# A change to a kernel

A Trainium2 kernel in raw Bass. Each change is traced through the code before it is run; then its result is given, and at the end why.

## The inputs

From the reference program:

~~~python
D_MODEL = 1024
BATCH = 1
SEQ = 512
DEPTH = 1
GRID_W = 64
CTX_LEN = 256
MIX_WIDTH = D_MODEL // 2
HEAD_DIM = 64
GQA_HEADS = MIX_WIDTH // HEAD_DIM
GQA_KV_HEADS = GQA_HEADS // 4
NA_HEADS = MIX_WIDTH // HEAD_DIM
NA_WIN_ROWS = 8
NA_WIN_COLS = 16
FOURIER_WIDTH = MIX_WIDTH
FOURIER_GROUPS = 4
FOURIER_GROUP_DIM = FOURIER_WIDTH // FOURIER_GROUPS
CONV_WIDTH = MIX_WIDTH
CONV_KERNEL = 31
N_BRANCHES = 4
N_EXPERTS = 16
N_EXPERT_GROUPS = 4
EXPERTS_PER_GROUP = N_EXPERTS // N_EXPERT_GROUPS
TOP_K = 2
EXPERT_FF = D_MODEL // 2
Q_BLOCK = 128
ROPE_THETA = 10000.0
EPS = 1e-6
ATTN_SCALE = HEAD_DIM ** -0.5
GQA_Q_WIDTH = GQA_HEADS * HEAD_DIM
GQA_KV_WIDTH = GQA_KV_HEADS * HEAD_DIM
NA_WIDTH = NA_HEADS * HEAD_DIM
PROJ_SIZES = (GQA_Q_WIDTH, GQA_KV_WIDTH, GQA_KV_WIDTH, NA_WIDTH, NA_WIDTH, NA_WIDTH,
              FOURIER_WIDTH, 2 * CONV_WIDTH, N_BRANCHES * D_MODEL)
PROJ_SPLITS = tuple(int(v) for v in np.cumsum(PROJ_SIZES)[:-1])
DEPTH_2 = 2
RET_HEADS = 4
def setup_inputs(seed=0):
    out = dict(first_inputs(seed))
    for name, value in second_inputs(seed + 1).items():
        if name != "x":
            out[name + "_2"] = value
    return out
def setup_inputs(seed=0):
    import zlib
    import numpy as np
    out = dict(_drawn_inputs(seed))
    spreads = {}
    factors = {'norm1_g': 3.274,
     'q_norm_g': 8.0,
     'k_norm_g': 8.0,
     'na_rpb': 8.0,
     'conv_b': 3.572,
     'conv_norm_g': 5.69,
     'attn_norm_w_2': 2.677,
     'ret_norm_w_2': 6.888,
     'dsa_kv_norm_w_2': 8.0,
     'final_norm_w_2': 2.669}
    for name, (base, spread) in spreads.items():
        noise = np.random.default_rng([zlib.crc32(name.encode()), seed]).standard_normal(out[name].shape)
        drawn = base * np.exp(spread * noise) if base else spread * noise
        out[name] = jnp.asarray(drawn.astype(out[name].dtype))
    for name, factor in factors.items():
        out[name] = (out[name] * factor).astype(out[name].dtype)
    return out
~~~

## The kernel

This version passes the check below. Parts that the changes do not touch are left out, as marked.

~~~python
from contextlib import ExitStack
import concourse.bass as bass
from concourse import mybir
import numpy as np
F32 = mybir.dt.float32
F32R = mybir.dt.float32r
I32 = mybir.dt.int32
ALU = mybir.AluOpType
ACT = mybir.ActivationFunctionType
AX = mybir.AxisListType
P = 128
D = 1024
S = 512
C = 256
HD = 64
NK = D // P
NT = S // P
NC = C // P
UN = 512
UK = UN // P
# ... lines 21 to 27 left out
NEXP = 16
FF = 4096
NHEADS = 16
KEYS = S + C
# ... lines 32 to 48 left out
    def at(self, name, k=1):
        v = self.n.get(name, 0) + k
        for i, adds in self.frames:
            if adds.get(name, 0):
                v = i * adds[name] + v
        return v
    def next(self, name, k=1):
        v = self.at(name, k)
        self.skip(name, k)
        return v
    def skip(self, name, k=1):
        self.n[name] = self.n.get(name, 0) + k
# ... lines 61 to 63 left out
        before = dict(self.n)
# ... lines 65 to 68 left out
        got = {s: v - before.get(s, 0) for s, v in self.n.items() if v != before.get(s, 0)}
# ... lines 70 to 92 left out
def program(nc, t, out, turns, only_first=False):
    ctx = ExitStack()
    with ctx:
        def sb(name, shape, dt=F32):
            return ctx.enter_context(nc.sbuf_tensor(name, shape, dt))
        def flat(ap):
            return ap.rearrange("p a b -> p (a b)")
        sems = Sems(nc, ctx)
        X = sb("X", [P, NT, D])
# ... lines 102 to 107 left out
        ST = [sb(f"ST{i}", [P, UK, S]) for i in range(2)]
        G = sb("G", [P, NK, S])
        Z = sb("Z", [P, 4, S + 2 * PADT])
        F = sb("F", [P, 2, 512])
        AT = sb("AT", [P, 3 * KEYS])
# ... lines 113 to 116 left out
        VT = sb("VT", [P, V_ALL])
        MODP = sb("MODP", [P, 52, 2])
        MOD = MODP[:, 4:52, :]
        CF = sb("CF", [P, 2, NK, 2])
# ... lines 121 to 123 left out
        IDN = sb("IDN", [P, P])
# ... lines 125 to 131 left out
        SM = sb("SM", [P, 4, 32])
        MXA, MXB, NM, DEN, RD = (sb(n, [P, 2]) for n in ("MXA", "MXB", "NM", "DEN", "RD"))
# ... lines 134 to 137 left out
        BKP = ctx.enter_context(nc.psum_tensor("BKP", [P, 2048], F32))
        BK = [BKP[:, i * 512:(i + 1) * 512] for i in range(4)]
        SC = ctx.enter_context(nc.psum_tensor("SCP", [P, 1024], F32))
        TP = ctx.enter_context(nc.psum_tensor("TPP", [P, 1024], F32))
        FOU = [SC[:, :], BKP[:, 0:1024]]
        OB = [BK[0][:, 0:HD], BK[1][:, 0:HD]]
        OT = [BK[0][s * HD:(s + 1) * HD, :] for s in range(2)]
        SCS = [SC[:, :], BKP[:, 1024:2048]]
# ... lines 146 to 157 left out
        CTX = [flat(ST[i][:])[:, 0:D] for i in range(2)]
# ... lines 159 to 162 left out
        STB = [ST[0][:], ST[1][:], XN[:, :, 256:768]]
        RPR = G[:, 4:8, :]
        OBR = [TP[:, 0:HD], TP[:, 512:512 + HD]]
        PR = [AT[:, b * KEYS:(b + 1) * KEYS] for b in range(2)]
        SB = [AT[:, 2 * KEYS:3 * KEYS], flat(W[1][:, 2:4, :])[:, 0:KEYS]]
        PTB_1 = [(W[0][:], W[1][:, 0:2, :]), (BV[:, 0:4, :], BV[:, 4:6, :])]
        PT2 = [W[0][:], XN[:, :, 256:768]]
# ... lines 170 to 175 stand in the diff
        WOH = [[aH[:], aL[:], aH[:], WH[l][:]] for l in range(2)]
        WOL = [[WL[l][:], WL[1 - l][:], WL[l][:], aL[:]] for l in range(2)]
        TB = [TP[:, 0:512], TP[:, 512:1024], SC[:, 0:512], SC[:, 512:1024]]
        YF = F[:, 0, :]
        QX = [flat(WH[s][:])[:, 0:S] for s in range(2)]
        KX = [flat(WH[s][:])[:, S:S + KEYS] for s in range(2)]
        KL = [flat(WH[s][:])[:, S + KEYS:S + 2 * KEYS] for s in range(2)]
        MW = [W[0][:], W[1][:], G[:, 4:8, :], AT[:, 0:UK * UN].rearrange("p (k n) -> p k n", k=UK),
              BV[:, 0:4, :], BV[:, 4:8, :]]
        SQUARED = [flat(ST[0][:])[:, D:2 * D], flat(ST[1][:])[:, D:2 * D], SC[:, :], BKP[:, D:2 * D]]
# ... lines 186 to 201 left out
        CVM, CVR, CVW = AT[:, 0:512], AT[:, 512:1024], AT[:, 1152:1664]
# ... lines 203 to 211 left out
        CU, CT = G[:, 0:4, :], G[:, 4:8, :]
# ... lines 213 to 220 left out
        IX = [SEL[:, tt, 0:(tt + 1) * P] for tt in range(NT)]
# ... lines 222 to 237 left out
        YT = [XN[:, 2 + b, :] for b in range(2)]
# ... lines 239 to 256 left out
        def _(sp):
# ... lines 258 to 358 left out
            def gate_unit(u, col):
                load(gblk(GWS[u]), t["w_in"][0][:, bass.ds(col, 256)].rearrange("(k p) c -> p k c", p=P), f"side_landed{u}")
# ... lines 361 to 364 left out
            def heads(count, base, nk, bias=None, before=None, gates=None, first=True, next_bias=None):
# ... lines 366 to 369 left out
                def values(h, s):
                    load(VS[s][:, 0:nk // P, :], pick(v_d, h)[0:nk, :].rearrange("(t p) d -> p t d", p=P), f"head_landed{s}")
                if first:
                    for s in range(2):
                        if before:
                            before(s)
                        qk(base + s, s)
                    for s in range(2):
# ... lines 378 to 384 stand in the diff
                    for s in range(2):
                        sp.wait_ge(sems["head_lo"], T.next("head_lo"))
# ... lines 387 to 390 left out
                    for s in range(2):
                        if bias is None:
                            T.skip("head_nm", NT)
                        else:
# ... lines 395 to 401 stand in the diff
                if gates is not None and base == 0:
                    for u in range(2):
                        next_gates(u, gates + 2048 + 256 * u)
# ... lines 405 to 411 stand in the diff
                        sp.wait_ge(sems["head_lo"], T.next("head_lo"))
                        sp.sem_inc(sems["paused"], 1)
                        qk(base + count + s, s)
# ... lines 415 to 421 stand in the diff
                if h < 2:
                    for b in range(2):
# ... lines 424 to 439 left out
            def mixed_heads(wo):
# ... lines 441 to 444 left out
                def values(h, s):
                    load(VS[s][:, 0:NT, :], pick(v_d, h)[0:S, :].rearrange("(t p) d -> p t d", p=P), f"head_landed{s}")
# ... lines 447 to 458 left out
                def later(i):
# ... lines 460 to 465 left out
                    for s in range(2):
                        sp.wait_ge(sems["head_o"], T.next("head_o"))
# ... lines 468 to 478 left out
                sp.wait_ge(sems["head_o"], T.next("head_o", 2))
# ... lines 480 to 486 left out
            def na_bias(h, s):
# ... lines 488 to 522 left out
            def experts_weights():
                first = T.at("w_lo", 1)
                T.skip("w_lo", NUNIT)
                expert = {}
                for m, (n, p) in enumerate(UNITS):
                    own = n if p < 4 else n - 1
                    sp.wait_ge(sems["w_lo"], first + m - (0 if m < 2 else 2))
# ... lines 530 to 553 left out
            def layer(l):
# ... lines 555 to 563 left out
                load(KNW, t["dsa_kv_norm_w_2"][bass.ds(l, 1), :].to_broadcast([P, P]), "lay_landed")
                load(RNW[:], t["ret_norm_w_2"].rearrange("l h d -> l (h d)")[bass.ds(l, 1), :].to_broadcast([P, 256]), "lay_landed")
# ... lines 566 to 577 left out
                def chunk(c):
                    blk(pick(t["w_up_2"], l), c * UN)
                    for hf in range(2):
                        unit(t["w_down_2"][bass.ds(l, 1), bass.ds(c * UN, UN), hf * UN:(hf + 1) * UN]
# ... lines 582 to 588 stand in the diff
                load(GF, row(t["final_norm_w_2"], D), "gf_landed")
            for i in range(NT):
                sp.wait_ge(sems["out_ready"], T.next("out_ready"))
# ... lines 592 to 594 left out
        def _(pool):
# ... lines 596 to 630 left out
            for jb in range(4 * NK):
                pool.wait_ge(sems["gt_ev"], jb + 2)
# ... lines 633 to 676 left out
        def _(pe):
# ... lines 678 to 707 left out
            def down(paired=False):
# ... lines 709 to 711 left out
                def part(j, ks):
                    for k in ks:
# ... lines 714 to 718 left out
                        mm = pe.matmul(BK[j], aL[:, k, cols], WH[s][:, k, :], start=False, stop=k == UK - 1,
                                       skip_group_check=True)
# ... lines 721 to 749 left out
            def normed_blk(form="F", n=UN):
                def turned(k):
                    for i in range(NT):
                        mm = pe.transpose(TB[k % 4][:, i * P:(i + 1) * P], XN[:, i, k * P:(k + 1) * P], IDN[:])
                    mm.then_inc(sems["norm_tr"], 1)
# ... lines 755 to 800 left out
            def x_turned(k0):
                def go(j):
                    k = k0 + j
                    if k >= 2:
                        pe.wait_ge(sems["norm_free"], T.next("norm_free"))
                    for i in range(NT):
                        c0 = (k % 2) * 512 + i * P
                        mm = pe.transpose(TP[:, c0:c0 + P], XN[:, i, k * P:(k + 1) * P], IDN[:])
                    mm.then_inc(sems["norm_tr"], 1)
# ... lines 810 to 828 left out
            def late_sums(first):
                for i in range(first, first + 4):
                    pe.wait_ge(sems["mod_lo"], 2 * NMOD + 2 * (i + 1))
                    for j in range(4):
                        c = 512 + (i * 4 + j) * 4
                        mm = pe.matmul(TP[:, c:c + 4], LSUM[i][:, j * P:(j + 1) * P], ONES, start=True, stop=True,
                                       skip_group_check=True)
# ... lines 836 to 865 left out
            def gates(n):
                u, j, half = n // 4, n % 4 // 2, n % 2
# ... lines 868 to 870 left out
                if half == 0:
                    pe.wait_ge(sems["gt_ev"], T.next("gt_ev"))
                for k in range(half * UK, half * UK + UK):
                    for a, (wp, ap) in enumerate(((wh, hH), (wl, hH), (wh, hL))):
                        mm = pe.matmul(BK[1][:, :], wp[:, k, j * P:(j + 1) * P], ap[:, k, :], start=k == 0 and a == 0,
                                       stop=k == NK - 1 and a == 2, skip_group_check=True)
                if half == 1:
                    mm.then_inc(sems["side_mm"], 1)
            def attend(count, loads, keys, PTB, read, beside=None):
                chunks = lambda n: range(0, keys(n % NT), 512)
                def scores(n):
# ... lines 882 to 884 left out
                    nk = keys(tt)
                    for c0 in range(0, nk, 512):
                        c1 = min(nk, c0 + 512)
                        dst = SCS[n % 2][:, c0:c1]
                        pe.matmul(dst, QX[s][:, tt * P:(tt + 1) * P], KX[s][:, c0:c1], start=True, stop=False,
                                  skip_group_check=True)
                        mm = pe.matmul(dst, QX[s][:, tt * P:(tt + 1) * P], KL[s][:, c0:c1], start=False, stop=True,
# ... lines 892 to 914 stand in the diff
                        if n + 2 < 2 * NT or not last:
                            pe.wait_ge(sems[read], T.next(read))
                            scores(n + 2)
                        else:
                            T.skip(read)
                        if beside:
# ... lines 921 to 927 stand in the diff
                T.skip("head_ptc:full", 2)
                scores(0)
                scores(1)
                body(True, False)
                pe.sem_inc(sems["paused"], 1)
                if count > 4:
                    T.loop(count // 2 - 2, lambda i: body(False, False))
# ... lines 935 to 945 stand in the diff
                    s, tt = (n // NT) % 2, n % NT
                    if tt == 0:
                        pe.wait_ge(sems["head_lo"], T.next("head_lo"))
                    dst, qx = SC2[n % 2][:, 0:(tt + 1) * P], QX[s ^ l][:, tt * P:(tt + 1) * P]
                    pe.matmul(dst, qx, KX[s ^ l][:, 0:(tt + 1) * P], start=True, stop=False, skip_group_check=True)
                    pe.matmul(dst, qx, KL[s ^ l][:, 0:(tt + 1) * P], start=False, stop=True,
                              skip_group_check=True).then_inc(sems["head_s"], 1)
                def turned(n):
                    pe.wait_ge(sems["head_exp"], T.next("head_exp"))
                    pe.wait_ge(sems["head_ptc"], T.next("head_ptc:free"))
                    for kt in range(n % NT + 1):
                        c0 = n % 2 * 512 + kt * P
                        mm = pe.transpose(TP[:, c0:c0 + P], PR[n % 2][:, kt * P:(kt + 1) * P], IDN[:])
                    mm.then_inc(sems["head_pt"], 1)
                def values(s, free=True):
                    pe.wait_ge(sems["head_ptc"], T.next("head_ptc:full", NT))
                    if s == 0 and free:
                        pe.wait_ge(sems["head_y"], T.next("head_y"))
                    pe.wait_ge(sems[f"head_landed{s}"], T.next(f"head_landed{s}", 16))
                    rows = slice(s * HD, (s + 1) * HD)
                    for kt in range(NT):
                        mm = pe.matmul(OT2[rows, kt * P:S], VS[s][:, kt, :], PT2[s][:, kt, kt * P:S], start=kt == 0,
                                  stop=kt == NT - 1, skip_group_check=True)
                    if s == 1:
                        pe.wait_ge(sems["head_rd"], T.next("head_rd", 2))
                        for tt in range(NT):
                            mm = pe.matmul(RD2[:, tt * P:(tt + 1) * P], RDW[tt // 2][:, tt % 2, :, :].rearrange("p s c -> p (s c)"), IDN[:],
                                           start=True, stop=True, skip_group_check=True)
                    mm.then_inc(sems["head_o"], 1)
# ... lines 975 to 1005 left out
                def body(i):
                    first, last = i == 0, i == 5
                    for n in range(2 * NT):
                        if n + 2 < 2 * NT or not last:
                            pe.wait_ge(sems["head_nm"], T.next("head_nm"))
# ... lines 1011 to 1019 left out
                pe.sem_inc(sems["head_o"], 2)
# ... lines 1021 to 1038 left out
                pe.wait_ge(sems["head_y"], T.next("head_y"))
# ... lines 1040 to 1058 left out
            def rows_of(src, bank):
                for k in range(NK):
                    mm = pe.matmul(bank[:, k * P:(k + 1) * P], src[:, k * P:(k + 1) * P], IDN[:], start=True, stop=True,
                                   skip_group_check=True)
# ... lines 1063 to 1100 left out
            pe.matmul(TP[:, 64:128], M_ONE, RT(5).rearrange("p t e -> p (t e)"), start=True, stop=True,
                      skip_group_check=True).then_inc(sems["rt_pe"], 1)
# ... lines 1103 to 1176 left out
                    def go(j):
                        index()
                        if j == 3 and IXTURNS[u] == 5:
                            index()
# ... lines 1181 to 1264 left out
        def _(act):
# ... lines 1266 to 1289 left out
            def copies(dst, cols=UN, nj=4, ready=None, each=None):
                def go():
                    for j in range(nj):
                        out(j, nj)
                        if each:
                            each(j)
                        act.activation(dst(j), BK[j][:, 0:cols], ACT.Copy).then_inc(sems[BANKS[j]], 1)
                    for j in range(nj, 4):
                        act.sem_inc(sems[BANKS[j]], 1)
                    if ready:
                        act.wait_ge(sems[BANKS[nj - 1]], T.at(BANKS[nj - 1]))
                        act.sem_inc(sems[ready], 1)
# ... lines 1302 to 1328 left out
            def half_square(i, hf, ready):
                act.wait_ge(sems[ready], T.next(ready))
                cols = slice(hf * UN, (hf + 1) * UN)
                act.activation(XN[:, i, cols], X[:, i, cols], ACT.Square, scale=1.0 / 32,
                               accum_out=SM[:, hf, i:i + 1]).then_inc(sems["norm_ss"], 1)
            def tile_square(i, ready):
                act.wait_ge(sems[ready], T.next(ready))
                for hf in range(2):
                    cols = slice(hf * UN, (hf + 1) * UN)
                    act.activation(XN[:, i, cols], X[:, i, cols], ACT.Square, scale=1.0 / 32,
                                   accum_out=SM[:, hf, i:i + 1]).then_inc(sems["norm_ss"], 1)
            def squares(name, src, nt, ready=None):
                for i in range(nt):
                    if ready:
                        act.wait_ge(sems[ready], T.next(ready))
                    act.activation((CTN if nt == NC else XN)[:, i, :], src(i), ACT.Square, accum_out=SM[:, 0, i:i + 1]).then_inc(
# ... lines 1345 to 1348 left out
            def norms_in(i):
                if i == 0:
                    act.wait_ge(sems["ctx_landed"], T.next("ctx_landed", 16 * NC))
                    for j in range(NC):
                        act.activation(CTN[:, j, :], CTX[j], ACT.Square, accum_out=SM[:, 0, j:j + 1]).then_inc(
                            sems["norm_ss"], 1)
                if i == 2:
                    act.wait_ge(sems["norm_rd"], T.next("norm_rd"))
                    act.wait_ge(sems["x_landed"], T.next("x_landed", 16 * NT))
                    for j in range(NT):
                        act.activation(SQUARED[j], X[:, j, :], ACT.Square,
                                       accum_out=SM[:, 0, j:j + 1]).then_inc(sems["norm_ss"], 1)
# ... lines 1361 to 1372 left out
            for i in range(NMOD):
                norms_in(i)
                for m in (2 * i + 2, 2 * i + 3):
                    if m < 2 * NMOD:
                        mod_hi(m)
                    if m % 2 == 0:
                        act.wait_ge(sems["mod_used"], 2 * i + 2)
                        act.activation(F[0:4, 0, :], BK[0][0:4, :], ACT.Copy).then_inc(sems["bank_free0"], 1)
# ... lines 1381 to 1421 left out
            for g in range(4):
                act.wait_ge(sems["fo_b"], T.next("fo_b"))
                act.activation(ST[0][:, g, :], TP[:, 0:512], ACT.Copy).then_inc(sems["fo_o"], 1)
            act.wait_ge(sems["fo_o"], T.next("fo_o", 4))
            act.sem_inc(sems["st_filled0"], 1)
            def conv_gate():
                for j in range(4):
                    out(j)
                    act.activation(CT[:, j, :], BK[j], ACT.Sigmoid).then_inc(sems[BANKS[j]], 1)
# ... lines 1431 to 1437 left out
            def gates(n, first, more):
                if more or n < 4:
                    gate_hi(1 - n // 4, n % 4)
                if n % 2:
                    b = n // 2 % 2
                    act.wait_ge(sems["side_mm"], T.next("side_mm"))
                    if not first or n >= 4:
                        act.wait_ge(sems[f"gt_stored{b}"], T.next(f"gt_stored{b}", 16))
                    act.activation(F[:, b, :], BK[1], ACT.Copy).then_inc(sems["gt_ev"], 1)
            def attend(count, keys, biased, PTB, beside=None, final=False):
                def rounded(s):
                    act.wait_ge(sems[f"qk_landed{s}"], T.next(f"qk_landed{s}", 64))
                    act.activation(QX[s], QS[s][:], ACT.Copy, scale=1.0 if biased else SCALE)
                    act.activation(KX[s][:, 0:keys(NT - 1)], KS[s][:, 0:keys(NT - 1)], ACT.Copy).then_inc(sems["head_hi"], 1)
                def exponential(n):
                    nk = keys(n % NT)
                    act.wait_ge(sems["head_nm"], T.next("head_nm"))
# ... lines 1455 to 1461 stand in the diff
                        if n + 1 < 2 * NT or not last:
                            exponential((n + 1) % (2 * NT))
                        if tt == 1 and not (last and s == 1):
                            rounded(1 - s)
                        if beside:
                            beside(n, first, not (last and final))
                        if tt == 0:
                            act.wait_ge(sems["head_o"], T.next("head_o:free"))
                        for c, c0 in enumerate(range(0, keys(tt), 512)):
                            c1 = min(c0 + 512, keys(tt))
                            bank = (n if keys(tt) <= 512 else c) % 2 * 512
# ... lines 1473 to 1490 left out
            def mixed_attention(l):
                def exponential(n):
                    nk = (n % NT + 1) * P
                    act.wait_ge(sems["head_nm"], T.next("head_nm"))
                    act.activation(PR[n % 2][:, 0:nk], SB[n % 2][:, 0:nk], ACT.Exp, bias=NM[:, n % 2:n % 2 + 1], scale=-1.0,
                                   accum_out=DENS[:, n // NT, n % NT:n % NT + 1]).then_inc(sems["head_exp"], 1)
                def output(i):
                    act.wait_ge(sems["head_y"], T.next("head_y"))
                    act.activation(hH[:, bass.ds(i + 2, 1), :].rearrange("p a q -> p (a q)"), YF, ACT.Copy).then_inc(
# ... lines 1500 to 1514 left out
                def body(i, first, last):
                    for n in range(2 * NT):
# ... lines 1517 to 1521 left out
                        if tt == 0:
                            act.wait_ge(sems["head_o"], T.next("head_o:free"))
                        act.wait_ge(sems["head_pt"], T.next("head_pt"))
                        if first and n == NT:
# ... lines 1526 to 1529 left out
                        if n == 2 and not first:
# ... lines 1531 to 1538 left out
                T.skip("head_o:free", 2)
            act.sem_inc(sems["gt_ev"], 1)
            for u in range(2):
                T.skip(f"side_landed{u}", 16 * NLATE)
            for q in range(4):
# ... lines 1544 to 1549 stand in the diff
                    T.skip(b)
            def y_hi(i):
                if i == 2:
# ... lines 1553 to 1577 left out
            def spread(name):
                act.wait_ge(sems[name + "_pe"], T.next(name + "_pe"))
                act.activation(GB, SC[:], ACT.Copy).then_inc(sems[name + "_gb"], 1)
# ... lines 1581 to 1586 left out
            act.activation(A2B, SC[:], ACT.Copy).then_inc(sems["bc_gb"], 1)
# ... lines 1588 to 1595 left out
            act.activation(G2B, SC[:], ACT.Copy).then_inc(sems["bc_gb"], 1)
            split("norm", NK, hH[:])
            act.wait_ge(sems["rt_pe"], T.next("rt_pe"))
            act.activation(LG, SC[0:2 * NEXP, 0:S], ACT.Copy).then_inc(sems["rt_act"], 1)
# ... lines 1600 to 1602 left out
            def experts():
                done = T.at("gemm_done:out", 0)
                T.skip("gemm_done:out", 4 * NUNIT)
                free = T.at("gemm_done:w", 0)
                T.skip("gemm_done:w", 4 * (NUNIT - 1))
                def hi_of(m):
                    at = [s0, 1 - s0, 2, 3][m % 4]
                    act.wait_ge(sems[f"w_landed{at}"], T.next(f"w_landed{at}", 16))
                    if m == 1:
                        act.wait_ge(sems["gemm_done"], free + 4)
# ... lines 1613 to 1615 left out
                def x_hi(n, half):
                    act.wait_ge(sems["x_tr"], 2 * n + half + 1)
# ... lines 1618 to 1620 left out
                def y_out(n):
# ... lines 1622 to 1624 left out
                    for hf in range(2):
                        ins = act.activation(YT[n % 2][:, hf * 512:(hf + 1) * 512], SC[:, hf * 512:(hf + 1) * 512], ACT.Copy)
                    ins.then_inc(sems["y_evac"], 1)
# ... lines 1628 to 1630 left out
                for n, p in STEPS:
# ... lines 1632 to 1641 left out
                    if p == 4 and n < NTILE:
                        act.wait_ge(sems["gemm_done"], done + 4 * (UNIT_AT[n, 3] + 1))
                        act.activation(SIG, BK[2 * (n % 2)], ACT.Sigmoid).then_inc(sems["s_sig"], 1)
# ... lines 1645 to 1653 left out
            for i in range(NT):
                act.wait_ge(sems["x3"], T.next("x3"))
                act.activation(Y2[:, i, :], X[:, i, :], ACT.Square, scale=1.0 / 32, accum_out=SM[:, 0, i:i + 1]).then_inc(
# ... lines 1657 to 1661 left out
                act.activation(Y2[:, i, :], XN[:, i, :], ACT.Square, scale=1.0 / 32, accum_out=SM[:, 1, i:i + 1]).then_inc(
# ... lines 1663 to 1667 left out
            def layer(l):
# ... lines 1669 to 1678 left out
                def indexed(u):
                    def go(j):
                        relu()
                        if j == 3 and IXTURNS[u] == 5:
                            relu()
# ... lines 1684 to 1709 left out
                def relus(u):
                    def go():
                        for j in range(4):
                            indexed(u)(j)
# ... lines 1714 to 1798 left out
        def _(v):
# ... lines 1800 to 1804 left out
            def link(ins):
                ins.then_inc(sems[link_sem], 1)
                v.wait_ge(sems[link_sem], T.next(link_sem))
# ... lines 1808 to 1914 left out
            for m in range(2):
                ins = v.tensor_copy(CF[:, 1, :, m], TP[:, V_C + 8 * m:V_C + 8 * m + 8])
# ... lines 1917 to 1949 left out
            for r, m in ((0, 0), (1, 1)):
                ins = v.scalar_tensor_tensor(AF[:, r, :], MOD[:, 8:16, m], 1.0, VT[:, V_N1:V_N2], ALU.add, ALU.mult)
# ... lines 1952 to 2034 left out
            def conv_in():
                for j in range(4):
                    out(j)
                    v.tensor_tensor(Z[:, j, PADT:PADT + S], BK[j], CT[:, j, :], ALU.mult).then_inc(sems[BANKS[j]], 1)
                v.wait_ge(sems[BANKS[3]], T.at(BANKS[3]))
# ... lines 2040 to 2046 stand in the diff
                    v.scalar_tensor_tensor(QX[s][HD:P, :], QS[s][HD:P, :], 1.0 if bias is not None else SCALE,
                                           QX[s][HD:P, :].bitcast(F32), ALU.mult, ALU.subtract)
                    v.tensor_tensor(KL[s][:, 0:nk], KS[s][:, 0:nk], KX[s][:, 0:nk].bitcast(F32),
                                    ALU.subtract).then_inc(sems["head_lo"], 1)
                def top(n, bias):
                    nk = keys(n % NT)
                    if n % NT == 0 and load_incs:
                        v.wait_ge(sems[f"bias_landed{n // NT}"], T.next(f"bias_landed{n // NT}", load_incs))
                    v.wait_ge(sems["head_s"], T.next("head_s"))
                    c = n % 2
                    if bias is None:
                        ins = v.tensor_reduce(NM[:, c:c + 1], SCS[c][:, 0:nk], AX.X, ALU.max, negate=True)
                    else:
# ... lines 2060 to 2092 stand in the diff
                if other is None:
                    body(0, True, False, bias, bias)
                else:
                    body(0, True, False, bias, bias)
                    body(1, False, False, bias, other)
                    bias = other
                done = 1 if other is None else 2
# ... lines 2100 to 2113 stand in the diff
                c = slice(q * 512, (q + 1) * 512)
                v.wait_ge(sems["side_hi"], T.next("side_hi"))
                v.tensor_tensor(GWL[u][:, c], GWS[u][:, c], GWH[u][:, c].bitcast(F32), ALU.subtract).then_inc(sems["side_lo"], 1)
            def conv_taps(j0):
                def go(i, n):
                    if n < 4 or j0 == 0 or not (isinstance(i, int) and i == 3):
                        gate_lo(1 - n // 4, n % 4)
                    if isinstance(i, int) and i * 2 * NT + n == NTAP:
                        return
                    at = n if isinstance(i, int) and i == 0 else i * (2 * NT) + n
                    for j in (j0, j0 + 1):
                        x, w = Z[:, j, bass.ds(at, S)], CW[:, j, bass.ds(at, 1)]
                        if isinstance(i, int) and i == 0 and n == 0:
                            ins = v.tensor_scalar(CU[:, j, :], x, w, None, ALU.mult)
                        else:
                            ins = v.scalar_tensor_tensor(CU[:, j, :], x, w, CU[:, j, :], ALU.mult, ALU.add)
                    link(ins)
# ... lines 2131 to 2137 stand in the diff
                v.tensor_tensor(KL[s ^ l][:, 0:S], KS[s][:, 0:S], KX[s ^ l][:, 0:S].bitcast(F32),
                                ALU.subtract).then_inc(sems["head_lo"], 1)
            def mixed_attention(l, chosen, dilated, beside):
                def top(n, bias):
# ... lines 2142 to 2145 left out
                    v.tensor_tensor_reduce(SB[c][:, 0:nk], SC2[c][:, 0:nk], bias(tt), -SCALE, -TAKEN, ALU.add, ALU.min,
                                           NM[:, c:c + 1]).then_inc(sems["head_nm"], 1)
                def inverse(s):
                    v.wait_ge(sems["head_exp"], T.at("head_exp"))
                    link(v.reciprocal(RDS[:, s, :], DENS[:, s, :]))
                    for half in range(2):
                        ins = v.tensor_copy(RDW[half][:, :, s, :],
                                            RDS[:, s, 2 * half:2 * half + 2].unsqueeze(2).to_broadcast([P, 2, HD]))
                    ins.then_inc(sems["head_rd"], 1)
                def put(i):
                    v.wait_ge(sems["head_o"], T.next("head_o"))
                    link(v.tensor_copy(YF, RD2))
                    v.tensor_tensor(YF, OT2, YF, ALU.mult).then_inc(sems["head_y"], 1)
# ... lines 2159 to 2183 left out
                def body(i, first, last, bias, bias_next):
                    for n in range(2 * NT):
                        s, tt = n // NT, n % NT
                        if not (first and n == 0):
                            v.wait_ge(sems["head_exp"], T.next("head_exp"))
                        if n + 1 < 2 * NT or not last:
                            top((n + 1) % (2 * NT), bias if n + 1 < 2 * NT else bias_next)
                        if n == 0 and not first:
                            v.wait_ge(sems["head_o"], T.next("head_o"))
# ... lines 2193 to 2211 left out
                v.wait_ge(sems["head_exp"], T.next("head_exp"))
                v.wait_ge(sems["head_o"], T.next("head_o"))
# ... lines 2214 to 2232 left out
            def na_bias(s, tt, sc, sb, least):
                if tt == 0:
                    link(v.scalar_tensor_tensor(ES[s][:], ES[s][:], 1 / SCALE,
                                                MSK[:].unsqueeze(1).to_broadcast([P, 14, 64]), ALU.mult, ALU.add))
                    v.sem_inc(sems["paused"], 1)
                j0 = 2 * (NT - 1 - tt)
                c = tt % 2
                add_min(sb[:, 0:S], sc[:, 0:S], flat(ES[s][:, j0:j0 + 8, :]), MXA[:, c:c + 1])
# ... lines 2241 to 2247 stand in the diff
            def y_lo(i):
                v.wait_ge(sems["yb_hi"], T.next("yb_hi"))
                v.tensor_tensor(YL[i], YS[i], YH[i].bitcast(F32), ALU.subtract).then_inc(sems["yb_used"], 1)
            def conv_square():
                for j in range(4):
                    ins = v.tensor_scalar(CU[:, j, :], CU[:, j, :], VT[:, V_CB + j:V_CB + j + 1], None, ALU.add)
                link(ins)
                v.tensor_tensor(CT, CU, CU, ALU.mult).then_inc(sems["cv_step"], 1)
            def conv_norm():
                v.wait_ge(sems["cv_pe"], T.next("cv_pe"))
                link(v.tensor_scalar(CVM, SC[:, 0:512], 1.0 / 512, EPS, ALU.mult, ALU.add))
                v.sem_inc(sems["cv_step"], 1)
                rsqrt(CVR, CVM, CVW)
            def conv_scale():
                for j in range(4):
                    ins = v.scalar_tensor_tensor(CU[:, j, :], CU[:, j, :], VT[:, V_CG + j:V_CG + j + 1], CVR,
                                                 ALU.mult, ALU.mult)
                link(ins)
# ... lines 2266 to 2270 left out
            def gated(i, hb):
                def go():
                    v.wait_ge(sems["act_ready"], 2 * i + hb + 1)
                    for j in range(4):
                        dst = BV[:, hb * 4 + j, :] if i == 0 else F[:, j % 2, :]
                        out(j)
                        v.tensor_tensor(dst, BK[j], GTS[hb][:, j, :], ALU.mult).then_inc(sems[BANKS[j]], 1)
                        if i:
                            v.wait_ge(sems[BANKS[j]], T.at(BANKS[j]))
                            link(v.tensor_tensor(BV[:, hb * 4 + j, :], BV[:, hb * 4 + j, :], F[:, j % 2, :], ALU.add))
                    v.wait_ge(sems[BANKS[3]], T.at(BANKS[3]))
                    v.sem_inc(sems["side_used"], 1)
# ... lines 2283 to 2309 left out
            for dst, src in ((flat(ST[0][:])[:, D:2 * D], AF[:, 2, :]), (flat(ST[1][:])[:, 0:D], MOD[:, 24:24 + NK, 0]),
                             (flat(ST[1][:])[:, D:2 * D], MOD[:, 40:40 + NK, 0])):
                ins = v.tensor_copy(dst.rearrange("p (k c) -> p k c", k=NK), src.unsqueeze(2).to_broadcast([P, NK, P]))
# ... lines 2313 to 2316 left out
            def add_x(hb, gain, ready=None):
                def go():
                    for j in range(4):
                        if ready and j:
                            v.sem_inc(sems[ready], 1)
                        xs = X[:, j, hb * UN:(hb + 1) * UN]
                        out(j)
                        if gain:
                            v.tensor_tensor(F[:, j % 2, :], BK[j], GB[:, hb * UN:(hb + 1) * UN], ALU.mult).then_inc(
                                sems[BANKS[j]], 1)
                            v.wait_ge(sems[BANKS[j]], T.at(BANKS[j]))
                            link(v.tensor_tensor(xs, xs, F[:, j % 2, :], ALU.add))
                        else:
                            v.tensor_tensor(xs, xs, BK[j], ALU.add).then_inc(sems[BANKS[j]], 1)
                            if ready:
                                v.wait_ge(sems[BANKS[j]], T.at(BANKS[j]))
                    if ready:
                        v.sem_inc(sems[ready], 1)
                return go
            def add_out(hb):
                def go():
                    for j in range(4):
                        xs = X[:, j, hb * UN:(hb + 1) * UN]
                        out(j)
                        v.tensor_tensor(F[:, j % 2, :], BK[j], GB[:, hb * UN:(hb + 1) * UN], ALU.mult).then_inc(
                            sems[BANKS[j]], 1)
                        v.wait_ge(sems[BANKS[j]], T.at(BANKS[j]))
                        link(v.tensor_tensor(xs, xs, F[:, j % 2, :], ALU.add))
                        v.sem_inc(sems["x2"], 1)
                        if hb and j:
                            tile_norm(j - 1, 5 if j == 1 else 1)
                    if hb:
                        tile_norm(3, 1)
# ... lines 2350 to 2383 left out
            for e in range(NEXP):
                ins = v.memset(SM[:, 3, e:e + 1], float(NEXP - e))
# ... lines 2386 to 2467 left out
                def go():
                    for j in range(4):
                        out(j)
                        if j >= 2:
                            v.wait_ge(sems["hid_lo"], T.next("hid_lo"))
                        make(F[:, j % 2, :], j).then_inc(sems[BANKS[j]], 1)
                        if j:
                            rest(j - 1)
                    rest(3)
                    v.wait_ge(sems["hid_lo"], T.next("hid_lo", 2))
# ... lines 2478 to 2679 left out
                    def go():
                        for j in range(NT):
                            out(j)
                            xs = X[:, j, hf * UN:(hf + 1) * UN]
                            v.tensor_tensor(xs, xs, BK[j], ALU.add).then_inc(sems[BANKS[j]], 1)
                            v.wait_ge(sems[BANKS[j]], T.at(BANKS[j]))
                            v.sem_inc(sems["x4"], 1)
                            if hf == 1 and l == 0:
                                tile_norm(j, 5 if j == 0 else 1)
                            if hf == 1 and l == 1:
                                y = root(j, "norm", 5 if j == 0 else 1)
                                if j == 0:
                                    v.wait_ge(sems["gf_landed"], T.next("gf_landed", 16))
                                v.scalar_tensor_tensor(XN[:, j, :], X[:, j, :], y, GF, ALU.mult, ALU.mult).then_inc(
                                    sems["out_ready"], 1)
# ... lines 2695 to 2722 left out
    count = ((diff >= 0) & (diff <= 128)).astype(int) + ((diff >= 0) & (diff % 4 == 0)) + ((diff >= 0) & (diff % 16 == 0))
# ... lines 2724 to 2772 left out
~~~

## The check

Each version is built for the chip and then run in the instruction-level simulator with its race detector on. The run must end, and the outputs must be finite and agree with the reference within bounds. A version can fail by a data race, a semaphore race, a deadlock, NaN or inf, wrong values, a read of memory that it has not written, or a refusal by the build. The simulator fills memory that was never written with NaN and refuses most reads of bytes that still belong to an earlier tile. The race detector takes semaphore waits and drains, with what follows from them, as order. Queue order serves between TensorE's matmuls and transposes, except in the row-tile case below; on another engine it does not order a compute instruction's write after an earlier compute instruction's read, whatever the distance. It also counts as data races, when nothing orders them, two engines on one PSUM bank and 32-partition quadrant, reads included; two matmuls from different row tiles of one tiling mode into one bank and quadrant; and two Pool instructions in which different Q7 cores both read or both write the same 16 partitions, the cores being counted from each operand's start partition. A wait on an engine's compute instruction covers its earlier compute instructions. Most reads of SBUF or PSUM bytes last written under another tensor's name are refused, padding included.

## Change 1, to the kernel above

~~~diff
--- before.py
+++ after.py
@@ -170,6 +170,8 @@
         SC2, OT2, RD2 = [SC[:, 0:512], BK[2]], BK[0], BK[1]
         DENS, RDS = (F[:, 1, c * 8:c * 8 + 8].rearrange("p (s t) -> p s t", s=2) for c in range(2))
         TINY = F[:, 1, 16:17]
+        DENA, RDA = (AF[:, r, :].rearrange("p (s t) -> p s t", s=2) for r in (3, 0))
+        RDP = [SC[:, 768:1024], BKP[:, 1792:2048]]
         RDW = [AT[:, c:c + 256].rearrange("p (t s c) -> p t s c", t=2, s=2) for c in (512, 1280)]
         WO2 = [BK[3], SC[:, 512:1024]]
         WOR = [ST[0][:], ST[1][:], G[:, 4:8, :], G[:, 0:4, :]]
@@ -378,7 +380,7 @@
                         if bias is not None:
                             bias(s, s)
                         values(base + s, s)
-                T.skip("head_oe", 2)
+                T.skip("head_o", 2)
                 def later(i):
                     if gates is not None:
                         next_gates(0, i * 512 + (gates + 512))
@@ -395,7 +397,7 @@
                             sp.wait_ge(sems["head_nm"], T.next("head_nm", NT))
                             sp.sem_inc(sems["paused"], 1)
                             bias(i * 2 + (2 + s), s)
-                        sp.wait_ge(sems["head_oe"], T.next("head_oe"))
+                        sp.wait_ge(sems["head_o"], T.next("head_o"))
                         sp.sem_inc(sems["paused"], 1)
                         values(i * 2 + (base + 2 + s), s)
                 T.loop(count // 2 - 1, later)
@@ -405,7 +407,7 @@
                 T.skip("head_nm", 2 * NT)
                 if next_bias is None:
                     T.skip("head_lo", 2)
-                    sp.wait_ge(sems["head_oe"], T.next("head_oe", 2))
+                    sp.wait_ge(sems["head_o"], T.next("head_o", 2))
                     sp.sem_inc(sems["paused"], 1)
                 else:
                     for s in range(2):
@@ -415,7 +417,7 @@
                     for s in range(2):
                         next_bias(s, s)
                     for s in range(2):
-                        sp.wait_ge(sems["head_oe"], T.next("head_oe"))
+                        sp.wait_ge(sems["head_o"], T.next("head_o"))
                         sp.sem_inc(sems["paused"], 1)
                         values(base + count + s, s)
             def retention_head(h, s):
@@ -582,7 +584,6 @@
                              .rearrange("a k n -> (a k) n"))
                 sp.sem_inc(sems["paused"], 1)
                 T.loop(FF // UN, chunk)
-            T.skip("head_o", 2 * 10)
             if not only_first:
                 for l in range(2):
                     layer(l)
@@ -892,23 +893,30 @@
                                        skip_group_check=True)
                     mm.then_inc(sems["head_s"], 1)
                 def turned(n):
-                    pe.wait_ge(sems["head_pn"], T.next("head_pn"))
+                    pe.wait_ge(sems["head_exp"], T.next("head_exp") if read == "head_nm" else T.at("head_exp", 0))
                     for c, c0 in enumerate(chunks(n)):
                         pe.wait_ge(sems["head_ptc"], T.next("head_ptc:free"))
                         bank = (n if len(chunks(n)) == 1 else c) % 2 * 512
                         for k0 in range(c0, min(c0 + 512, keys(n % NT)), P):
                             mm = pe.transpose(TP[:, bank + k0 - c0:bank + k0 - c0 + P], PR[n % 2][:, k0:k0 + P], IDN[:])
                         mm.then_inc(sems["head_pt"], 1)
-                def values(s):
+                def values(s, free=True):
                     done = sum(len(chunks(tt)) for tt in range(NT))
                     pe.wait_ge(sems["head_ptc"], T.next("head_ptc:full", done))
-                    pe.wait_ge(sems["head_oe"], T.next("head_oe"))
+                    if s == 0 and free:
+                        pe.wait_ge(sems["head_y"], T.next("head_y"))
                     pe.wait_ge(sems[f"head_landed{s}"], T.next(f"head_landed{s}", 16 * loads))
                     nk = keys(NT - 1) // P
                     for kt in range(nk):
                         q0 = kt * P if keys(0) == P else 0
                         mm = pe.matmul(OT[s][:, q0:S], VS[s][:, kt, :], PTB[s][kt // 4][:, kt % 4, q0:S], start=kt == 0,
                                        stop=kt == nk - 1, skip_group_check=True)
+                    if s == 1:
+                        pe.wait_ge(sems["head_rd"], T.next("head_rd", 2))
+                        for tt in range(NT):
+                            mm = pe.matmul(RDP[tt // 2][:, tt % 2 * P:(tt % 2 + 1) * P],
+                                           RDA[:, :, tt].unsqueeze(2).to_broadcast([P, 2, HD]), IDN[:],
+                                           start=True, stop=True, skip_group_check=True)
                     mm.then_inc(sems["head_o"], 1)
                 def body(first, last):
                     for n in range(2 * NT):
@@ -921,7 +929,7 @@
                             beside(n)
                         turned(n)
                         if n % NT == 0 and not (first and n == 0):
-                            values(1 if n == 0 else 0)
+                            values(1 if n == 0 else 0, not first)
                 for b in BANKS:
                     pe.wait_ge(sems[b], T.at(b))
                 pe.sem_inc(sems["head_o"], 2)
@@ -935,11 +943,10 @@
                 body(False, True)
                 values(1)
                 T.skip("head_ptc:free", 2)
-                pe.wait_ge(sems["head_oe"], T.next("head_oe", 2))
+                pe.wait_ge(sems["head_y"], T.next("head_y"))
             attend(8, 1, lambda tt: KEYS, PTB_1, "head_exp", gates)
             T.skip("head_nm", 8 * NT)
             attend(8, 1, lambda tt: KEYS, PTB_1, "head_nm", gates)
-            T.skip("head_exp", 8 * NT)
             T.skip("side_used", 8)
             def mixed_attention(l):
                 def scores(n):
@@ -1455,7 +1462,7 @@
                     src = SB[n % 2] if biased else SCS[n % 2]
                     act.activation(PR[n % 2][:, 0:nk], src[:, 0:nk], ACT.Exp, bias=NM[:, n % 2:n % 2 + 1],
                                    scale=-1.0 if biased else 1.0,
-                                   accum_out=DEN[:, n % 2:n % 2 + 1]).then_inc(sems["head_exp"], 1)
+                                   accum_out=DENA[:, n // NT, n % NT:n % NT + 1]).then_inc(sems["head_exp"], 1)
                 def body(last, first=False):
                     for n in range(2 * NT):
                         s, tt = n // NT, n % NT
@@ -1544,6 +1551,7 @@
                 gate_hi(0, q)
             attend(8, lambda tt: KEYS, False, PTB_1, gates)
             attend(8, lambda tt: KEYS, True, PTB_1, gates, True)
+            T.skip("head_y", 8)
             hi(G[:, 4:8, :])
             def skip_banks():
                 for b in BANKS:
@@ -2040,7 +2048,7 @@
             v.wait_ge(sems["rpb_stored"], T.at("rpb_stored", 16 * 8))
             link(v.memset(Z[:], 0.0))
             blk(conv_in, False)
-            def attend(count, keys, bias, put_out, load_incs, other=None, beside=None):
+            def attend(count, keys, bias, stage, load_incs, other=None, beside=None):
                 def remainders(s):
                     nk = keys(NT - 1)
                     v.wait_ge(sems["head_hi"], T.next("head_hi"))
@@ -2060,33 +2068,34 @@
                         v.sem_inc(sems["paused"], 1)
                         ins = bias(n // NT, n % NT, SCS[c], SB[c], NM[:, c:c + 1])
                     ins.then_inc(sems["head_nm"], 1)
-                def normalise(n):
-                    c, nk = n % 2, keys(n % NT)
-                    v.wait_ge(sems["head_exp"], T.next("head_exp"))
-                    link(v.reciprocal(RD[:, c:c + 1], DEN[:, c:c + 1]))
-                    v.tensor_scalar(PR[c][:, 0:nk], PR[c][:, 0:nk], RD[:, c:c + 1], None, ALU.mult).then_inc(
-                        sems["head_pn"], 1)
-                def put(i, s):
-                    v.wait_ge(sems["head_o"], T.next("head_o"))
-                    put_out(i, s)
+                def inverse(s):
+                    v.wait_ge(sems["head_exp"], T.at("head_exp"))
+                    v.reciprocal(RDA[:, s, :], DENA[:, s, :]).then_inc(sems["head_rd"], 1)
+                def put(i):
+                    dst = ST[stage][:, bass.ds(i, 1), :].rearrange("p a q -> p (a q)")
+                    v.wait_ge(sems["head_o"], T.next("head_o", 2))
+                    for half in range(2):
+                        ins = v.tensor_copy(dst[:, half * 256:(half + 1) * 256], RDP[half])
+                    link(ins)
+                    v.tensor_tensor(dst, BK[0], dst, ALU.mult).then_inc(sems["head_y"], 1)
+                    T.skip("head_y")
                 def body(i, first, last, bias, bias_next):
                     for n in range(2 * NT):
                         s, tt = n // NT, n % NT
+                        if not (first and n == 0):
+                            v.wait_ge(sems["head_exp"], T.next("head_exp"))
                         if n + 1 < 2 * NT or not last:
                             top((n + 1) % (2 * NT), bias if n + 1 < 2 * NT else bias_next)
-                        normalise(n)
+                        if tt == NT - 1:
+                            inverse(s)
                         if beside:
                             beside(i, n)
-                        if tt == 1:
-                            if not (last and s == 1):
-                                remainders(1 - s)
-                            if s == 1:
-                                put(i, 0)
-                            elif not first:
-                                put(i - 1, 1)
+                        if tt == 1 and not (last and s == 1):
+                            remainders(1 - s)
+                        if n == 1 and not first:
+                            put(i - 1)
                 v.wait_ge(sems["w_lo"], T.at("w_lo", 0))
                 v.sem_inc(sems["head_go"], 1)
-                v.sem_inc(sems["head_oe"], 2)
                 T.skip("head_o", 2)
                 remainders(0)
                 top(0, bias)
@@ -2100,14 +2109,9 @@
                 v.sem_inc(sems["paused"], 1)
                 T.loop(count // 2 - 1 - done, lambda i: body(i + done, False, False, bias, bias))
                 body(count // 2 - 1, False, True, bias, bias)
-                put(count // 2 - 1, 1)
-                T.skip("head_oe", count + 2)
-                v.wait_ge(sems["head_oe"], T.at("head_oe", 0))
-            def to_stage(b):
-                def go(i, s):
-                    v.tensor_copy(ST[b][s * HD:(s + 1) * HD, bass.ds(i, 1), :].rearrange("p a q -> p (a q)"),
-                                  OT[s]).then_inc(sems["head_oe"], 1)
-                return go
+                v.wait_ge(sems["head_exp"], T.next("head_exp"))
+                put(count // 2 - 1)
+                v.wait_ge(sems["head_y"], T.at("head_y", 0))
             v.wait_ge(sems["fo_b"], T.next("fo_b", 4))
             v.wait_ge(sems["st_written1"], T.at("st_written1", stored(STORES_1, 1, "nv")))
             def gate_lo(u, q):
@@ -2131,7 +2135,7 @@
                 return go
             for q in range(4):
                 gate_lo(0, q)
-            attend(8, lambda tt: KEYS, None, to_stage(1), 0, beside=conv_taps(0))
+            attend(8, lambda tt: KEYS, None, 1, 0, beside=conv_taps(0))
             def mixed_remainders(s, l):
                 v.wait_ge(sems["head_hi"], T.next("head_hi"))
                 v.tensor_tensor(QX[s ^ l][HD:P, :], QS[s][HD:P, :], QX[s ^ l][HD:P, :].bitcast(F32), ALU.subtract)
@@ -2241,7 +2245,7 @@
                 link(add_min(sb[:, S:KEYS], sc[:, S:KEYS], RNW[:], MXB[:, c:c + 1]))
                 return v.tensor_tensor(least, MXA[:, c:c + 1], MXB[:, c:c + 1], ALU.min)
             v.wait_ge(sems["st_written0"], T.at("st_written0", stored(STORES_1, 0, "fourier")))
-            attend(8, lambda tt: KEYS, na_bias, to_stage(0), 16 * 2, beside=conv_taps(2))
+            attend(8, lambda tt: KEYS, na_bias, 0, 16 * 2, beside=conv_taps(2))
             v.sem_inc(sems["na_done"], 1)
             link(v.memset(ONE, 1.0))
             lo(G[:, 4:8, :])
~~~

### Trace

1. The hunks in order.
- Names: DENA = AF row 3, RDA = AF row 0, each read as (s, t). RDP = SC columns 768:1024 and BKP columns 1792:2048.
- SP `heads`: five hunks replace `head_oe` by `head_o` in skips and waits.
- SP: `T.skip("head_o", 2 * 10)` goes.
- PE `turned`: waits on `head_exp` instead of `head_pn`.
- PE `values`: `head_y` for s == 0, and four RDP matmuls after `head_rd` for s == 1. `body` passes `not first`; the end waits `head_y`; `T.skip("head_exp", 8 * NT)` goes.
- ACT: the exponential's accumulator goes to DENA; `T.skip("head_y", 8)` is added.
- DVE `attend`: normalise is replaced by `inverse`, `put` works on pairs, `head_exp` waits move, `to_stage` goes, and both calls pass a stage number.

2. Does the new output fit its banks? `KEYS` = 512 + 256 = 768. SCS[0] is SC[:, :], of which columns 0:768 are used; SCS[1] is BKP 1024:2048, used 1024:1792. RDP[0] takes the last 256 columns of SC's second bank, RDP[1] the last 256 of BKP's fourth bank. Columns are disjoint. Scores for c0 = 512 occupy the other half of those same two banks, on all 128 partitions. The Trainium skill's PSUM page guards by bank and quadrant, and disjoint columns still collide. Order between engines is therefore needed; step 6 follows it.

3. SP counts. PE gives `pe.sem_inc(sems["head_o"], 2)` per attend, then one per `values`: 8. SP skips 2, waits 2 × 3 in the loop and 2 at the tail, giving 10 per attend and 20 for two. The removed skip was 20. These agree.

4. `head_exp` counts on PE. In the unbiased attend, `read` is `head_exp`: 8 tiles × 4 trips = 32 advances, and `turned` uses `T.at("head_exp", 0)`, the value just reached. In the biased attend `turned` itself advances 32. So the removed skip is replaced. On DVE the body skips the wait only at first n = 0, making 31 waits, and one more stands before the last `put`: 32.

5. `head_y` and the statistics. DVE raises `head_y` once per `put`, 4 per attend. PE waits at s == 0 in trips 1, 2, 3 and once at the end: 4. ACT skips 8 for the two attends. `inverse(0)` at DVE n = 3 waits for exp(3), `inverse(1)` at n = 7 for exp(7). Could the next exp(0) overwrite DENA[:, 0, 0] first? It waits for the `head_nm` of top(0), issued at n = 7 after `inverse(0)`, and a wait on a compute instruction covers the engine's earlier compute instructions; that closes. RDA is rewritten at n = 3 of the next trip, after `put` at n = 1 waited on `head_o`, hence after the RDP matmuls read it. Whether AF row 3 exists and whether row 0 is needed later stands in lines left out.

6. Now the RDP writes, at the second trip, n = 0, on PE. The order is: wait `head_exp` for exp(0), `scores(2)` into SC[:, 0:768], `turned(0)`, then `values(1)`. The latter waits `head_ptc` for the previous four tiles, `head_landed1` and `head_rd` twice. The second `head_rd` came from DVE's n = 7 of the previous trip. Then come matmuls into SC[:, 768:1024] and BKP[:, 1792:2048].

7. What can read those banks then? DVE at n = 1 waits exp(0), then runs top(2). In the unbiased call that is `v.tensor_reduce(NM[:, c:c + 1], SCS[c][:, 0:nk], ...)`, reading SC[:, 0:768] after `head_s` of `scores(2)`. Its needs are met before PE reaches `values(1)`. Does `values(1)` wait on top(2)? Its semaphores come from ACT's earlier copies, from loads and from the earlier reciprocal; none follows top(2). Does top(2) wait on `values(1)`? Only `put(i - 1)` waits `head_o`, and it stands after top(2) in n = 1. So a PE write and a DVE read share SC's second bank, all four quadrants, with no order.

8. ACT shows the same for RDP[1]. In body n = 0 it issues exponential(1), reading `SCS[1][:, 0:768]`, BKP 1024:1792. PE at that point has waited only for exp(0). The copies of tile 7 on ACT belong to the previous body's n = 7, before exponential(1) in its queue, so the `head_ptc` full count does not imply it. The `head_ptc:free` waits in `turned(0)` concern older copies as well, since new copies must follow new transposes. So the RDP[1] matmuls and exp(1) are unordered in BKP's fourth bank.

9. Could the reads of RDP be ordered? `put` copies RDP[0] and RDP[1] at DVE n = 1 after `head_o`. PE at n = 1 waits exp(1), then issues `scores(3)` into BKP 1536:1792, the bank of RDP[1]. exp(1) needs top(1), from DVE n = 0, not `put`. PE next waits `head_y` only in `values(0)` at n = 4. So this read against a PE write is unordered too. Data survives `start=True`, since the skill says only bits are cleared, but the collision remains.

10. The last trip: `values(1)` comes after every score tile has been exponentiated (`turned(7)` waits exp(7)), and `put` follows `head_o`; that one is clean. The faults lie in trips 1 to 3 at n = 0 and 1.

11. The stationary operand `RDA[:, :, tt].unsqueeze(2).to_broadcast([P, 2, HD])` yields 128 columns with steps 4 and 0, partitions in dim 0; the neighbouring mixed attention materialises it in RDW first. The Trainium skill does not forbid a zero step in the stationary operand, and nothing printed shows a refusal. The output rows (s, c) match OT's rows s·64 + c, so the values would be right. `put` takes a single PSUM input in its product, BK[0], with `dst` in SBUF, which is legal.

12. Deadlock: `put` waits for `values(1)`, which needs `head_rd` from an earlier DVE step; PE's `values(0)` at n = 4 needs `put` at DVE n = 1. No cycle appears.

13. Weighing: counts and arithmetic close. The RDP columns sit in banks that DVE and ACT read as scores, and no wait separates them from the PE writes in the second trip of the first attend. That is unordered by the semaphores themselves, so it does not depend on a schedule. The forecast is a data race as a PSUM bank conflict; a build refusal of the broadcast operand is the lesser possibility.

Verdict before the run: it fails with a data race (chance of passing: 6 in 100).

### Result

The version was refused by the build.

~~~text
AssertionError: matmul: the stationary operand (lhsT) lowers to [[32, 128], [4, 2], [0, 64]], which must be a [K, M] pattern with exactly one free dimension (got 3 dims including the partition dim); slice or rearrange lhsT so its free dims merge (the compiler back end: "RHS AP can only have one free dimension")
  line 67, in loop: body(i)
  line 942, in <lambda>: T.loop(count // 2 - 2, lambda i: body(False, False))
  line 932, in body: values(1 if n == 0 else 0, not first)
  line 917, in values: mm = pe.matmul(RDP[tt // 2][:, tt % 2 * P:(tt % 2 + 1) * P],
~~~

## Trying a fix

The message refuses the stationary operand of the RDP matmul: `RDA[:, :, tt].unsqueeze(2).to_broadcast([P, 2, HD])` lowers to [[32, 128], [4, 2], [0, 64]]. 128 is the partition count; s steps 4 over 2, the broadcast steps 0 over 64, so these free dimensions cannot merge. The change added that operand; step 11 held it acceptable. A repair needs one free dimension per stationary operand: one s at a time gives [0, 64], without a buffer. The build stopped before the unordered RDP accesses that steps 7 to 9 trace could show. Another bank is no cure, as `gates` holds BK[1]. BK[0] can serve twice: DVE copies the output, PE overwrites it with reciprocals, DVE multiplies. The now unused `head_oe` and `head_pn` order this, leaving `head_o` and `head_y` counts unchanged.

~~~diff
--- before.py
+++ after.py
@@ -172,5 +172,5 @@
         TINY = F[:, 1, 16:17]
         DENA, RDA = (AF[:, r, :].rearrange("p (s t) -> p s t", s=2) for r in (3, 0))
-        RDP = [SC[:, 768:1024], BKP[:, 1792:2048]]
+        RDP = [BK[0][s * HD:(s + 1) * HD, :] for s in range(2)]
         RDW = [AT[:, c:c + 256].rearrange("p (t s c) -> p t s c", t=2, s=2) for c in (512, 1280)]
         WO2 = [BK[3], SC[:, 512:1024]]
@@ -912,11 +912,14 @@
                         mm = pe.matmul(OT[s][:, q0:S], VS[s][:, kt, :], PTB[s][kt // 4][:, kt % 4, q0:S], start=kt == 0,
                                        stop=kt == nk - 1, skip_group_check=True)
+                    mm.then_inc(sems["head_o"], 1)
                     if s == 1:
                         pe.wait_ge(sems["head_rd"], T.next("head_rd", 2))
-                        for tt in range(NT):
-                            mm = pe.matmul(RDP[tt // 2][:, tt % 2 * P:(tt % 2 + 1) * P],
-                                           RDA[:, :, tt].unsqueeze(2).to_broadcast([P, 2, HD]), IDN[:],
-                                           start=True, stop=True, skip_group_check=True)
-                    mm.then_inc(sems["head_o"], 1)
+                        pe.wait_ge(sems["head_oe"], T.next("head_oe"))
+                        for r in range(2):
+                            for tt in range(NT):
+                                mm = pe.matmul(RDP[r][:, tt * P:(tt + 1) * P],
+                                               RDA[:, r, tt:tt + 1].to_broadcast([P, HD]), IDN[:],
+                                               start=True, stop=True, skip_group_check=True)
+                        mm.then_inc(sems["head_pn"], 1)
                 def body(first, last):
                     for n in range(2 * NT):
@@ -2075,7 +2078,6 @@
                     dst = ST[stage][:, bass.ds(i, 1), :].rearrange("p a q -> p (a q)")
                     v.wait_ge(sems["head_o"], T.next("head_o", 2))
-                    for half in range(2):
-                        ins = v.tensor_copy(dst[:, half * 256:(half + 1) * 256], RDP[half])
-                    link(ins)
+                    v.tensor_copy(dst, BK[0]).then_inc(sems["head_oe"], 1)
+                    v.wait_ge(sems["head_pn"], T.next("head_pn"))
                     v.tensor_tensor(dst, BK[0], dst, ALU.mult).then_inc(sems["head_y"], 1)
                     T.skip("head_y")
~~~

Each operand now has one free dimension, and score banks no longer receive reciprocals. `head_oe` orders the copy before the overwrite, `head_pn` the overwrite before the product, `head_y` the product before the next values(0). PE pauses at n = 0 until DVE reaches `put`, whose needs ACT meets from scores and transposes already issued. Risks are a refusal of step 0, left-out uses of the two reused semaphores or AF rows, and a left-out gate wait closing a cycle. Passing seems more likely than not. Chance of passing: 66 in 100.

The patched version passed the check.

The run confirms that a zero step is accepted in a single free dimension and that the reuse of BK[0] is free of reported races; the patched version was not run on a chip. The patch cures the fault; in return PE now waits in `values(1)` for the copy in `put`. "Another bank is no cure" is too strong: `gates` leaves BK[1] idle between a `gt_ev` and its next group. At n = 0, however, `values(1)` stands between the two halves of a group, so the reciprocal matmuls would have to move to use that gap. The race of steps 7 to 9 was never run alone.

## Why change 1 failed

Two adjacent free dimensions merge only if the outer step equals the inner step times the inner count, dimensions of one element aside, and a broadcast inside a strided dimension cannot meet that. The limit of one free dimension comes from the message. Before the change `normalise` scaled `PR` on DVE, so in `attend` no reciprocal was a stationary operand; `VS[s][:, kt, :]` has one free dimension.

On a chip. The build refuses this version, so no program exists and nothing reaches a chip.

The trace in hindsight. Step 11 had the deciding facts and closed wrongly. It wrote down "128 columns with steps 4 and 0", then asked only whether a zero step is allowed. The zero step was not the trouble: the patched version keeps it. The printed mixed attention was a warning: it copies the factors into `RDW` and passes `RDW[tt // 2][:, tt % 2, :, :].rearrange("p s c -> p (s c)")`, whose dimensions merge into one. Step 11 noticed the copy without asking what it bought.

Step 13 also ranked badly: the build comes before the simulator, so a refusal is met before any race.

Step 1 miscounted: four hunks in SP `heads`, not five, replace `head_oe` by `head_o`. The bank conflict of steps 7 to 9 follows from the printed waits but was not run. The patched version does not have it: `RDP` now lies in `BK[0]`, away from the score banks, and is written after a wait on `head_oe`.

To carry over. When a change gives a matmul a new stationary operand by slicing and broadcasting, write out its step and count pairs and check that the free dimensions merge into one. A broadcast does not merge with a strided dimension when both have more than one element.
